# A change to a kernel

A Trainium2 kernel in raw Bass. Each change is traced through the code before it is run; then its result is given, and at the end why.

## The inputs

From the reference program:

~~~python
D_MODEL = 1024
BATCH = 1
SEQ = 256
DEPTH = 2
GRID_W = 64
CTX_LEN = 256
N_MIXERS = 2
N_ATTN_LAYERS = (DEPTH + N_MIXERS - 1) // N_MIXERS
N_RET_LAYERS = DEPTH // N_MIXERS
HEAD_DIM = 64
N_HEADS = D_MODEL // HEAD_DIM
N_KV_HEADS = N_HEADS // 4
GQA_GROUP = N_HEADS // N_KV_HEADS
WINDOW = 128
ATTN_BLOCK = 128
ATTN_PROJ = (N_HEADS + 2 * N_KV_HEADS) * HEAD_DIM
RET_HEADS = D_MODEL // 256
RET_QK_DIM = D_MODEL // RET_HEADS
RET_V_DIM = 2 * D_MODEL // RET_HEADS
RET_VWIDTH = 2 * D_MODEL
RET_CHUNK = 128
RET_PROJ = 2 * D_MODEL + 2 * RET_VWIDTH
D_FF = -(-8 * D_MODEL // (3 * 256)) * 256
ROPE_BASE = 10000.0
EPS = 1e-6
NEG_INF = -1e30
CHUNK = 64
WIN_CHUNKS = WINDOW // CHUNK
BAND = (WIN_CHUNKS + 1) * CHUNK
ATTN_WIDTH = D_MODEL // 2
N_Q_HEADS = ATTN_WIDTH // HEAD_DIM
N_KV_HEADS_2 = N_Q_HEADS // 4
KV_WIDTH = N_KV_HEADS_2 * HEAD_DIM
LRU_WIDTH = D_MODEL
LRU_BLOCKS = 16
LRU_BLOCK = LRU_WIDTH // LRU_BLOCKS
CONV_WIDTH = 4
LRU_C = 8.0
N_MEM = 256
def setup_inputs(seed=0):
    out = dict(first_inputs(seed))
    for name, value in second_inputs(seed + 1).items():
        if name != "x":
            out[name + "_2"] = value
    return out
def setup_inputs(seed=0):
    import zlib
    import numpy as np
    out = dict(_drawn_inputs(seed))
    spreads = {}
    factors = {'norm1_g': 6.348,
     'norm2_g': 5.336,
     'attn_q_norm': 8.0,
     'attn_k_norm': 8.0,
     'attn_sink': 8.0,
     'ret_gn_g': 8.0,
     'gate_bias_2': 3.754,
     'attn_sinks_2': 200.0,
     'lru_ba_2': 64.0,
     'lru_bx_2': 200.0,
     'mem_norm_2': 8.0,
     'ffn1_norm_2': 8.0,
     'w_attn_out_2': 12.498,
     'conv_w_2': 7.709,
     'conv_b_2': 64.0,
     'lru_wa_2': 8.0,
     'lru_wx_2': 24.435,
     'lru_lambda_2': 8.0,
     'ffn2_norm_2': 8.0,
     'w_lru_out_2': 2.852}
    for name, (base, spread) in spreads.items():
        noise = np.random.default_rng([zlib.crc32(name.encode()), seed]).standard_normal(out[name].shape)
        drawn = base * np.exp(spread * noise) if base else spread * noise
        out[name] = jnp.asarray(drawn.astype(out[name].dtype))
    for name, factor in factors.items():
        out[name] = (out[name] * factor).astype(out[name].dtype)
    return out
~~~

## The kernel

This version passes the check below. Parts that the changes do not touch are left out, as marked.

~~~python
from contextlib import ExitStack
import numpy as np
import concourse.bass as bass
from concourse import mybir
F32 = mybir.dt.float32
F32R = mybir.dt.float32r
ALU = mybir.AluOpType
ACT = mybir.ActivationFunctionType
P = 128
D = 1024
DC = D // P
S = 256
# ... lines 13 to 20 left out
HEADS, HD, GROUP = 16, 64, 4
# ... lines 22 to 24 left out
LAYERS2 = 2
ROPE_BASE = 10000.0
GRID_W = 64
def shape_constants():
    tok = np.arange(S)
# ... lines 30 to 32 left out
        half = axis // 2
# ... lines 34 to 65 left out
class Job:
# ... lines 67 to 80 left out
    def taken(self, l, it, b):
        return self.block(l, it, b) + 3
# ... lines 83 to 132 left out
LOWS1, LOWS2 = ("rg", "gu1"), ("gua", "gub")
HALVES1, HALVES2 = ("rwo", "dn1"), ("dna", "dnb")
# ... lines 135 to 137 left out
        return count(first[:first.index(name)])
    return count(first) + count(second[:second.index(name)]) + l * count(second)
def lows(name, l, it, b):
# ... lines 141 to 153 stand in the diff
    name = SIDE[0] if k < first.body * first.iters else SIDE[1]
    k -= 0 if name == SIDE[0] else first.body * first.iters
    return name, k // JOBS[name].body, k % JOBS[name].body
# ... lines 157 to 179 left out
GATE_B, CONV_W, FFN1_N, MIX_N, CONV_B, BA, BX, LAM, MEM_N, FFN2_N, CUR = 0, 24, 56, 64, 72, 80, 88, 96, 104, 112, 120
# ... lines 181 to 195 left out
def build(nc, a, out, const_at):
    J = JOBS
    st = ExitStack()
    with st:
# ... lines 200 to 208 left out
        xT = sb("xT", [P, DC, 2 * S])
        h_all = sb("h_all", [P, 2, DC, 2 * S], F32R)
        h_hi, h_lo = h_all[:, 0], h_all[:, 1]
        rows = sb("rows", [P, 2 * D])
        prm = sb("prm", [P, 4, P])
        cur = sb("cur", [P, CUR + 24])
# ... lines 215 to 217 left out
        ones = sb("ones", [P, P])
# ... lines 219 to 225 left out
        rstd = sb("rstd", [P, S])
# ... lines 227 to 282 left out
        nf_m = rows[:, 0:2 * D].rearrange("p (c t) -> p c t", t=S)
# ... lines 284 to 301 left out
        x_done = sem("x_done")
# ... lines 303 to 311 left out
        sq_ok = sem("sq_ok")
        sqb_ok = sem("sqb_ok")
        ss_ok = sem("ss_ok")
        std_ok, rstd_ok = sem("std_ok"), sem("rstd_ok")
        nf_ok, nh_ok, h_ok = sem("nf_ok"), sem("nh_ok"), sem("h_ok")
# ... lines 317 to 327 left out
        cur_ok, conv_ok, xch_ok, xc_ok, zero_ok = [sem(k) for k in ("cur_ok", "conv_ok", "xch_ok", "xc_ok", "zero_ok")]
# ... lines 329 to 365 left out
        def heads_second():
            bs = []
            for p in range(WH // 2):
                o, gs = o_ps[p % 2], []
                for n in range(2):
                    h, half = 2 * p + n, slice(64 * n, 64 * n + 64)
                    gs.append(dict(
                        q=[q_2[half, p, r * P:(r + 1) * P] for r in range(2)], k=k_d[half, h // 4, :], nk=S,
                        mask=[bias2[:, h % 4, r * S:(r + 1) * S] for r in range(2)], bias=h, sink=sink_l[:, h:h + 1],
                        scale=HD ** -0.5, v=[v_2[:, t, 64 * (h // 4):64 * (h // 4) + 64] for t in range(2)], pair=p,
# ... lines 376 to 390 left out
        def norm_sums(n, half):
            return wk[:, 2 if half else 3, 0:S]
# ... lines 393 to 530 left out
        def _(pool):
# ... lines 532 to 535 left out
            pool.dma_start(ones[:, :], const("ones")).then_inc(in_ones, 16)
# ... lines 537 to 552 left out
            pool.dma_start(soft_in[:, 0:8], a["ret_decay_logit"].rearrange("o d h -> o (d h)").broadcast_to((P, 8))).then_inc(in_prm, 16)
            pool.dma_start(sinks[:, 0:16], a["attn_sink"].broadcast_to((P, 16))).then_inc(in_prm, 16)
            pool.dma_start(sinks[:, 16:32], a["attn_sinks_2"].rearrange("l (o h) -> o (l h)", o=1).broadcast_to((P, 16))).then_inc(in_prm, 16)
# ... lines 556 to 563 left out
            pool.wait_ge(x_done, X_START)
            for n, name in enumerate(("ahead", "behind", "since")):
                pool.dma_start(rows[:, n * 512:(n + 1) * 512], const(name)).then_inc(in_tabs, 16)
            def both_squares(name):
                k = pooled_both(name, 0)
                for n in range(3):
                    pool.wait_ge(sqb_ok, squared_before(name, None) + n + 1)
                    for c in range(2):
# ... lines 572 to 575 left out
                        pool.tensor_tensor(sq_total, act_buf[:, c, :], sq_total if n else act_buf[:, 0, :], ALU.add).then_inc(both_ok, 1)
# ... lines 577 to 581 left out
            def pooled_squares(name, l=None):
# ... lines 583 to 585 left out
                pool.tensor_tensor(total, total, sq_of[:, 1], ALU.add).then_inc(pooled, 1)
                pool.wait_ge(sqb_ok, n0 + 3)
                pool.wait_ge(pooled, k + 1)
                pool.tensor_tensor(total, total, sq_of[:, 1], ALU.add).then_inc(pooled, 1)
                pool.wait_ge(pooled, k + 2)
                pool.tensor_tensor(total[:, 0], total[:, 0], total[:, 1], ALU.add).then_inc(pooled, 1)
# ... lines 592 to 597 stand in the diff
                pool.wait_ge(acc_free, J["kvlru"].done(l))
                pool.tensor_tensor(GI[:], GI[:], XC[:], ALU.mult).then_inc(gx_ok, 1)
                first, _, _ = attn_base("second", l)
                for h in range(WH):
                    if h == 2:
# ... lines 603 to 605 left out
                        pool.tensor_tensor(h_lo[:, :, S:2 * S], XC[:], h_hi[:, :, S:2 * S], ALU.subtract).then_inc(lru_done, 1)
# ... lines 607 to 611 left out
                for b in range(J["mem_out"].per):
                    pool.wait_ge(mgh_ok, 1 + b + l * 4)
                    pool.tensor_tensor(h_lo[:, 2 * b:2 * b + 2, S:2 * S], gates[:, 2 * b:2 * b + 2, :], h_hi[:, 2 * b:2 * b + 2, S:2 * S],
                                       ALU.subtract).then_inc(mg_done, 1)
# ... lines 616 to 618 left out
        def _(pe):
# ... lines 620 to 623 left out
            def product(name, l=None, hi=h_hi, lo=h_lo, tok=slice(0, S), rows_of=None, needs=None, normed=None, squared=False,
# ... lines 625 to 627 left out
                def one(it, start=0):
                    for p in range(start, job.body):
                        b, u = divmod(p, per)
                        if u == 0 and free and isinstance(it, int) and it == 0:
                            pe.wait_ge(acc_free, free[b])
                        elif u == 0:
                            slot_free(job, l, it, b)
                        if needs:
                            pe.wait_ge(*needs(u, b))
# ... lines 637 to 650 left out
                        else:
                            t = tok if not callable(tok) else tok(b)
                            for cb in range(2):
                                o = acc[:, b % 2, cb, 0:t.stop - t.start] if merged is None else acc[:, b % 2, cb, :]
                                for k in range(nk):
                                    kk = u * KCH + k
                                    if normed is not None and not isinstance(normed, tuple) and cb == 0 and b == 0:
                                        pe.wait_ge(h_ok, normed + kk + 1)
                                    if scaled is not None and isinstance(it, int) and cb == 0 and b == 0 and kk % 2 == 0:
                                        pe.wait_ge(y_ok_c, scaled + kk // 2 + 1)
# ... lines 661 to 676 left out
                if isinstance(normed, tuple):
                    slot_free(job, l, 0, 0)
                    for half in range(2):
                        t = slice(half * S, half * S + S)
                        for p in range(per):
                            if not half:
                                unit_ready(job, l, 0, p)
                            for cb in range(2):
                                for k in range(KCH):
                                    if cb == 0:
                                        pe.wait_ge(h_ok, normed[half] + p * KCH + k + 1)
# ... lines 688 to 714 left out
            def wide_product(name, l, it, tiles, banks, free):
                job = J[name]
                for u in range(2):
                    unit_ready(job, l, it, 2 * u + 1)
                    for n, r in enumerate(tiles):
                        if u == 0 and free[n]:
                            pe.wait_ge(acc_free, free[n])
# ... lines 722 to 727 left out
            def rv_product():
                job = J["rv"]
                for it in range(job.iters):
                    if it == 0:
                        free = [job.block(None, 0, 0) + 1, None, job.block(None, 0, 1) + 1, None]
                    elif it == 1:
                        free = [None] * 4
                    else:
                        free = [job.taken(None, it - 2, 0), None, job.taken(None, it - 2, 1), None]
# ... lines 737 to 754 left out
            def turn_chunk(name, c, dst):
                job = J[name]
                b = (c - (16 if name == "ada0b" else 0)) // 2
                pe.wait_ge(acc_free, job.taken(None, b // job.per, b % job.per))
                return pe.matmul(dst, ada_s[:, c * P:(c + 1) * P], sel[:, :], start=True, stop=True)
            def both_sums(name):
                pe.wait_ge(both_ok, pooled_both(name, 2))
                for half in range(2):
                    t = slice(half * S, half * S + S)
                    pe.wait_ge(sqb_ok, squared_before(name, None) + 4 + half)
                    for n, src in enumerate((sq_total[:, t], act_buf[:, 0, t], act_buf[:, 1, t])):
                        mm = pe.matmul(norm_sums(None, half), ones[:, :], src, start=(n == 0), stop=(n == 2))
                    mm.then_inc(ss_ok, 1)
            def pooled_sum(name, l=None):
                pe.wait_ge(pooled, pooled_before(name, l) + 3)
                pe.wait_ge(sqb_ok, squared_before(name, l) + 4)
# ... lines 771 to 781 stand in the diff
                for g in range(4):
                    if s is in_c:
                        pe.wait_ge(x_done, g + 1)
                    if s is in_m and g == 3:
                        pe.wait_ge(x_done, X_START + 1)
# ... lines 787 to 860 left out
            pe.wait_ge(x_done, X_START)
# ... lines 862 to 942 left out
                    turn_y(h - 1)
            turn_y(RH - 1)
            pe.wait_ge(z_ok, RH - 1)
# ... lines 946 to 962 stand in the diff
                slot_free(job, l, 0, 0)
                slot_free(job, l, 0, 1)
                for p in range(2):
                    unit_ready(job, l, 0, p)
                    for cb in range(2):
                        for k in range(KCH):
                            for i, (ws, xs) in enumerate(((w_hi, h_hi), (w_hi, h_lo), (w_lo, h_hi))):
# ... lines 970 to 994 left out
                def recurrence_out(i):
# ... lines 996 to 1005 left out
                    for k in range(half * KCH // 2, (half + 1) * KCH // 2):
                        for n, (ws, xs) in enumerate(((w_hi, h_hi), (w_hi, h_lo), (w_lo, h_hi))):
                            mm = pe.matmul(o, ws[:, p % SLOTS, k, c], xs[:, u * KCH + k, mem],
# ... lines 1009 to 1012 left out
                recurrence_out(-1)
                attention("second", heads_second(), l, recurrence_out)
                _, pair0, _ = attn_base("second", l)
# ... lines 1016 to 1022 stand in the diff
                    pe.wait_ge(fin_y, c + 1)
                    for r in range(2):
                        mm = pe.transpose(fin_ps[r][c // 4][:, (c % 4) * P:(c % 4 + 1) * P], fin_rows[:, c, r * P:(r + 1) * P], ident[:, :])
                        if c % 4 == 3:
                            mm.then_inc(fin_t, 1)
            def token_sums(srcs, first, last):
                for n, src in enumerate(srcs):
                    for r in range(2):
                        mm = pe.matmul(acc[:, 0, r, 0:2], src[:, r * P:(r + 1) * P], ones[:, 0:2], start=(first and n == 0),
# ... lines 1032 to 1035 left out
            pe.wait_ge(acc_free, job.taken(l, job.iters - 1, 0))
            pe.wait_ge(pooled, pooled_before("dnb", l) + 3)
            token_sums([sq_of[:, 0, 0, :]], True, False)
            pe.wait_ge(sqb_ok, squared_before("dnb", l) + 4)
# ... lines 1040 to 1042 left out
        def _(act):
# ... lines 1044 to 1059 left out
            def step(name, evac, l, it, p):
                job = J[name]
                if name == "kvlru" and p >= 2:
                    split_diag(job, l, p)
                else:
                    split(job, l, it, p)
# ... lines 1066 to 1079 left out
            def rest(name, evac, l=None, table=None, between=(), first=LAG):
                job, late = J[name], evac[1] if isinstance(evac, tuple) else None
                if table:
                    act.preload_act_table(table)
                for p in range(first, job.body):
                    step(name, evac, l, 0, p)
                    evacuate(name, evac, l, 0, p - LAG)
                def one(it):
                    for p in range(job.body):
                        step(name, evac, l, it, p)
                        if p < LAG:
                            evacuate(name, evac, l, it - 1, job.body + p - LAG)
                        else:
                            evacuate(name, evac, l, it, p - LAG)
                        if late and p == LAG:
                            late(l, it - 1)
                for n, other in enumerate(between):
                    if n:
                        one(n)
                    other()
                start = max(len(between), 1)
                if job.iters > start:
                    with act.Fori(start, job.iters) as it:
                        one(it)
            def tail(prev, evac, l=None):
                for p in range(LAG):
                    evacuate(prev, evac, l, J[prev].iters - 1, J[prev].body + p - LAG)
            def squares(n, half, x_from):
# ... lines 1108 to 1116 stand in the diff
                    act.wait_ge(h_ok, 8 * n)
                act.activation(normed_in(n, half)[:], xT[:, :, t], ACT.Square).then_inc(sq_ok, 1)
            def norm(n, half, x_from, shift=None, split_out=True, layer=0):
                squares(n, half, x_from)
                deviations(n, half, shift, split_out, layer)
            def deviations(n, half, shift=None, split_out=True, layer=0, between=None, then=None):
                t = slice(half * S, half * S + S)
                src = normed_in(n, half)
                deviation(n, half)
                if then:
# ... lines 1127 to 1133 stand in the diff
                        else:
# ... lines 1135 to 1140 stand in the diff
                    act.wait_ge(rstd_ok, n)
                act.activation(std[:], norm_sums(n, half), ACT.Sqrt, bias=eps[:, 0:1], scale=1.0 / D).then_inc(std_ok, 1)
            def pair_deviation(n):
                if n:
                    act.wait_ge(rstd_ok, n)
                for half, dst in enumerate((std, std_c)):
                    act.wait_ge(ss_ok, n + half + 1)
                    act.activation(dst[:], norm_sums(n + half, half), ACT.Sqrt, bias=eps[:, 0:1], scale=1.0 / D).then_inc(std_ok, 1)
            def pair_deviations(n, shift, layer=0, between=None):
                pair_deviation(n)
                pair_high(n, shift, layer, between)
            def pair_high(n, shift, layer=0, between=None, beside=None):
                for half in range(2):
                    if half and between:
                        between()
                    for c in range(DC):
                        act.wait_ge(nf_ok, (n + half) * 8 + c + 1)
                        act.activation(h_hi[:, c, half * S:half * S + S], normed_in(n + half, half)[:, c, :], ACT.Identity,
                                       bias=mod[:, layer, shift * 8 + c, half:half + 1]).then_inc(nh_ok, 1)
                        if beside:
                            beside(half, c)
            def squared_both(name):
                def evac(l, it, b):
# ... lines 1164 to 1166 left out
                    if n < 3:
                        act.wait_ge(acc_free, J[name].taken(l, it, b))
                        act.activation(act_buf[:], xT[:, 2 * n:2 * n + 2, :], ACT.Square).then_inc(sqb_ok, 1)
                        return
                    for half in range(2):
                        t = slice(half * S, half * S + S)
                        if half:
                            act.wait_ge(acc_free, J[name].taken(l, it, b))
                        else:
                            act.wait_ge(xres_ok, BOTH.index(name) + 1)
                        act.activation(act_buf[:, :, t], xT[:, 2 * n:2 * n + 2, t], ACT.Square).then_inc(sqb_ok, 1)
# ... lines 1178 to 1235 left out
            def scaled_high(name, n, gain_col):
                def evac(l, it, b):
                    k = it * J[name].per + b
                    act.wait_ge(acc_free, J[name].taken(l, it, b))
                    if gain_col is not None:
                        for c in range(2 * k, 2 * k + 2):
                            act.activation(h_hi[:, c, 0:S], xT[:, c, 0:S], ACT.Identity, scale=gain_col(c)).then_inc(yh_ok, 1)
                    if k >= 2:
                        act.wait_ge(pooled, pooled_before(name, l) + k - 1)
                    act.activation(sq_of[:, min(k, 1)], xT[:, 2 * k:2 * k + 2, 0:S], ACT.Square).then_inc(sqb_ok, 1)
                return evac
            def gain_in(l, col):
                return lambda c: prm[:, 1 + l, col + c:col + c + 1]
# ... lines 1249 to 1267 left out
            def gate_up_merged(name, n0, scaled):
                buf, up = act_buf[:, :, 0:S], act_buf[:, :, S:2 * S]
                def evac(l, it, b):
                    n = n0 + it + (l * 22 if l is not None else 0)
                    if b == 0:
                        act.wait_ge(hid_ok, n)
                        act.copy(buf, acc[:, 0, :, S:2 * S]).then_inc(low_ok, 1)
                    else:
                        act.copy(up, acc[:, 1, :, S:2 * S]).then_inc(low_ok, 1)
                        if scaled:
                            act.wait_ge(gz_ok, n - 21)
                        else:
                            act.wait_ge(acc_free, J[name].taken(l, it, 0))
                        act.activation(buf, buf, ACT.Silu).then_inc(ga_ok, 1)
                def late(l, it):
                    n = n0 + it + (l * 22 if l is not None else 0)
                    act.wait_ge(gm_ok, n - 10)
                    act.copy(hid_hi[:, bass.ts(it, 2), 0:S], buf).then_inc(hid_hi_ok, 1)
                return evac, late
# ... lines 1287 to 1307 left out
            def memk(l, it, b):
                act.copy(km[:, 2 * b:2 * b + 2, :], acc[:, b, :, 0:S]).then_inc(acc_free, 1)
            def memv(l, it, b):
                act.copy(vm[:, b, :], wk[:, b]).then_inc(acc_free, 1)
            def xr(l, it, b):
# ... lines 1313 to 1340 left out
            def mem_out(l, it, b):
                act.wait_ge(mg_ok, 1 + b + l * 4)
                act.copy(h_hi[:, 2 * b:2 * b + 2, S:2 * S], gates[:, 2 * b:2 * b + 2, :]).then_inc(mgh_ok, 1)
            act.wait_ge(setup, 2)
            act.wait_ge(prm_ok, 1)
            act.activation(c_act[:], prm[:, 0, C_COL:C_COL + 16], ACT.Silu).then_inc(c_ok, 1)
# ... lines 1347 to 1357 left out
            for c in range(10):
                if c == 8:
                    tail("kv0", kv0)
                act.wait_ge(acc_free, J["kv0"].taken(None, 0, 0) if c >= 8 else J["q0"].done())
                if c >= 2:
                    act.wait_ge(hss, c - 1)
                act.activation(sq_b[:, c % 2, :], qk[:, c, :], ACT.Square).then_inc(hsq, 1)
            act.wait_ge(hss, 10)
            act.wait_ge(sd_zero, 1)
            act.activation(sd_b[0:20, 0, :], wk[0:20, 0, :], ACT.Sqrt, bias=eps[0:20, 0:1], scale=1.0 / HD).then_inc(hstd, 1)
# ... lines 1368 to 1394 left out
            def decays(h):
# ... lines 1396 to 1398 left out
                act.activation(d[:, 2:4, :], since, ACT.Exp, scale=decay[:, 0, h:h + 1]).then_inc(dc_e, 1)
                if h:
                    act.wait_ge(d_ok, h)
                act.activation(back_c, since, ACT.Exp, scale=decay[:, 1, 4 + h:5 + h], bias=decay[:, 2, 4 + h:5 + h]).then_inc(dc_e, 1)
            def gn(h):
                for r in range(2):
                    act.wait_ge(mv_ok, 2 * h + r + 1)
                    act.activation(gstd[:, r:r + 1], mv[:, r, 1:2], ACT.Sqrt, bias=eps[:, 0:1]).then_inc(gs_ok, 1)
# ... lines 1407 to 1415 left out
            rest("rg", rg, None, ACT.Silu, [lambda: None] * J["rg"].iters)
# ... lines 1417 to 1422 left out
                if h < RH:
                    gn(h)
            rest("rwo", scaled_high("rwo", None, None), None, None, [lambda: None] * J["rwo"].iters)
# ... lines 1426 to 1445 stand in the diff
                head("memv", l, "memk", memk)
                act.preload_act_table(ACT.Sqrt)
                def memv_xr(c):
# ... lines 1449 to 1455 stand in the diff
                    act.wait_ge(conv_ok, 16 * g + 16 + l * 32)
                    act.copy(h_hi[:, 4 * g:4 * g + 4, S:2 * S], XC[:, 4 * g:4 * g + 4, :]).then_inc(xch_ok, 1)
                rest("yr", yr, l, ACT.Gelu_apprx_tanh, [lambda: conv_high(0), lambda: None])
                head("q", l, "yr", yr)
                act.preload_act_table(ACT.Sigmoid)
# ... lines 1461 to 1465 left out
                def a_squared():
                    act.wait_ge(acc_free, J["kvlru"].taken(l, 0, 3))
                    for c in range(DC):
                        act.activation(XR[:, c, 0:S], R[:, c, :], ACT.Exp, scale=cur[:, CUR + 8 + c:CUR + 9 + c]).then_inc(e2_ok, 1)
                def a_itself():
                    for c in range(DC):
                        act.activation(R[:, c, :], R[:, c, :], ACT.Exp, scale=cur[:, CUR + c:CUR + c + 1]).then_inc(e2_ok, 1)
                def multiplier():
                    act.wait_ge(cl_ok, 1 + l)
                    act.activation(XR[:, :, 0:S], XR[:, :, 0:S], ACT.Sqrt, scale=-1.0, bias=ones[:, 0:1]).then_inc(mu_ok, 1)
# ... lines 1476 to 1478 left out
                act.copy(h_hi[:, :, S:2 * S], XC[:]).then_inc(lruh_ok, 1)
                rest("cq", cq_e, l)
                head("lru_out", l, "cq", cq_e)
                def recurrence_out(i):
                    for k in range(OUT_UNITS + LAG):
                        it, p = divmod(k, J["lru_out"].body)
                        if k >= LAG and split_step(k) == i:
                            if k < OUT_UNITS:
                                step("lru_out", None, l, it, p)
                            else:
                                step("attn_out", None, l, 0, k - OUT_UNITS)
                attention("second", heads_second(), l, recurrence_out)
                rest("attn_out", None, l)
                head("mem_out", l, "attn_out", None)
                rest("mem_out", None, l)
# ... lines 1494 to 1507 stand in the diff
                else:
                    tail("dnb", into_a, l)
            act.wait_ge(fin_sum, 1)
            act.activation(gstd[:, :], acc[:, 0, :, 0], ACT.Sqrt, bias=eps[:, 0:1], scale=1.0 / D).then_inc(fin_std, 1)
            act.wait_ge(fin_rec, 1)
            for r in range(2):
                act.wait_ge(fin_t, r + 1)
                act.activation(rows[:, r * D:r * D + 512], fin_ps[r][0], ACT.Copy, scale=gstd[:, r:r + 1]).then_inc(fin_ok[r], 1)
        @block.vector
        def _(dve):
            def split(job, l, it, p):
                s, nk = p % SLOTS, job.unit_chunks[p]
                dve.wait_ge(hi_done, job.split(l, it, p) + 1)
                dve.tensor_tensor(w_lo[:, s, 0:nk, :], raw[:, s, 0:nk, :], w_hi[:, s, 0:nk, :], ALU.subtract).then_inc(lo_done, 1)
            def split_diag(job, l, p):
# ... lines 1523 to 1526 left out
                dve.tensor_tensor(lo[64:128, :, 64:128], src[64:128], hi[64:128, :, 64:128], ALU.subtract).then_inc(lo_done, 1)
# ... lines 1528 to 1531 left out
            def step(name, l, it, p):
                job = J[name]
                if name == "kvlru" and p >= 2:
                    split_diag(job, l, p)
                else:
                    split(job, l, it, p)
# ... lines 1538 to 1551 left out
            def rest(name, evac, l=None, between=(), first=LAG):
                job, late = J[name], evac[1] if isinstance(evac, tuple) else None
                for p in range(first, job.body):
                    step(name, l, 0, p)
                    evacuate(name, evac, l, 0, p - LAG)
                def one(it):
                    for p in range(job.body):
                        step(name, l, it, p)
                        if p < LAG:
                            evacuate(name, evac, l, it - 1, job.body + p - LAG)
                        else:
                            evacuate(name, evac, l, it, p - LAG)
                        if late and p == LAG:
                            late(l, it - 1)
                for n, other in enumerate(between):
                    if n:
                        one(n)
                    other()
                start = max(len(between), 1)
                if job.iters > start:
                    with dve.Fori(start, job.iters) as it:
                        one(it)
# ... lines 1574 to 1576 left out
            def norm(n, half, gain_of, shift=None, split_out=True, layer=0, between=None):
                deviation(n)
                dve.wait_ge(rstd_ok, n + 1)
                normed_chunks(n, half, gain_of, rstd, shift, split_out, layer, between)
# ... lines 1581 to 1586 stand in the diff
                    dve.reciprocal((rstd, rstd_c)[half][:], (std, std_c)[half][:]).then_inc(rstd_ok, 1)
                inverse(0)
                if before:
                    inverse(1)
                    before()
                for half, r in enumerate((rstd, rstd_c)):
                    if half and not before:
                        inverse(1)
                    dve.wait_ge(rstd_ok, n + half + 1)
                    normed_chunks(n + half, half, gain_of(half), r, shift, True, layer, beside and (lambda c: beside(half, c)))
                    if not half and between:
                        between()
            def normed_chunks(n, half, gain_of, r, shift, split_out, layer, between=None):
                t = slice(half * S, half * S + S)
                nf_n = normed_in(n, half)
                def normed(c):
                    dve.scalar_tensor_tensor(nf_n[:, c, :], xT[:, c, t], gain_of(c), r[:], ALU.mult, ALU.mult).then_inc(nf_ok, 1)
                def low(c):
                    dve.wait_ge(nh_ok, 8 * split_before(n) + c + 1)
                    if shift is not None:
                        dve.scalar_tensor_tensor(h_lo[:, c, t], nf_n[:, c, :], mod[:, layer, shift * 8 + c, half:half + 1], h_hi[:, c, t],
                                                 ALU.add, ALU.subtract).then_inc(h_ok, 1)
                    else:
                        dve.tensor_tensor(h_lo[:, c, t], nf_n[:, c, :], h_hi[:, c, t], ALU.subtract).then_inc(h_ok, 1)
# ... lines 1611 to 1618 left out
            def attention(which, blocks, l=None, beside=None):
# ... lines 1620 to 1622 left out
                for s in attn_steps(blocks):
                    if s < steps:
                        gs, _ = blocks[s // 2]
                        for n, G in enumerate(gs):
# ... lines 1627 to 1636 left out
                            dve.tensor_tensor_reduce(G["probs"][:, i % PROBS, 0:G["nk"]], sc_ps[n][:, 0:G["nk"]], G["mask"][s % 2], G["scale"],
                                                     -3.0e38, ALU.add, ALU.max, smx[:, c:c + 1]).then_inc(m_raw, 1)
# ... lines 1639 to 1647 left out
                    if 0 <= t < steps:
                        gs, _ = blocks[t // 2]
                        for j in (2 * t, 2 * t + 1):
                            k = j % 8
                            dve.wait_ge(p_ok, first * 2 + 2 * j + 2)
                            dve.tensor_tensor(sden[:, k:k + 1], ssum[:, k:k + 1], ses[:, k:k + 1], ALU.add).then_inc(den_ok, 1)
# ... lines 1654 to 1664 left out
                    if q is not None:
                        for pair, o, hi, lo in blocks[q][1]:
                            dve.wait_ge(o_hi_ok, pair0 + pair + 1)
                            dve.tensor_tensor(lo, o, hi, ALU.subtract).then_inc(o_done, 1)
# ... lines 1669 to 1710 left out
            def residual2(factor, bpi, n, gain_col):
                def evac(l, it, b):
                    k = it * bpi + b
                    x = xT[:, 2 * k:2 * k + 2, 0:S]
                    dve.scalar_tensor_tensor(x, acc[:, b % 2, :, 0:S], factor, x, ALU.mult, ALU.add)\
                        .then_inc(acc_free, 1)
                    if gain_col is not None:
                        scaled_low(n, gain_col, k)
                return evac
            def residual2_merged(name, factor, bpi, n, gain_col):
                def evac(l, it, b):
                    k = it * bpi + b
                    x = xT[:, 2 * k:2 * k + 2, 0:S]
                    dve.scalar_tensor_tensor(x, acc[:, b % 2, :, 0:S], factor, x, ALU.mult, ALU.add).then_inc(half_ok, 1)
                    dve.wait_ge(half_ok, halves(name, l, it, b))
                    dve.scalar_tensor_tensor(x, acc[:, b % 2, :, S:2 * S], factor, x, ALU.mult, ALU.add).then_inc(acc_free, 1)
                    if gain_col is not None:
                        scaled_low(n, gain_col, k)
                return evac
# ... lines 1730 to 1739 left out
            def gate_up_merged(name, n0, scaled):
                buf, up = act_buf[:, :, 0:S], act_buf[:, :, S:2 * S]
                scale = rstd[:].unsqueeze(1).broadcast_to((P, 2, S))
                def evac(l, it, b):
                    n = n0 + it + (l * 22 if l is not None else 0)
                    part = up if b else buf
                    dve.wait_ge(low_ok, lows(name, l, it, b))
                    dve.tensor_tensor(part, acc[:, b, :, 0:S], part, ALU.add).then_inc(acc_free, 1)
                    dve.wait_ge(acc_free, J[name].taken(l, it, b))
                    if scaled:
                        dve.tensor_tensor(part, part, scale, ALU.mult).then_inc(gu_ok if b else gz_ok, 1)
                    if b:
                        if scaled:
                            dve.wait_ge(gu_ok, n - 21)
                        dve.wait_ge(ga_ok, n - 10)
                        dve.tensor_tensor(buf, buf, up, ALU.mult).then_inc(gm_ok, 1)
                def late(l, it):
                    n = n0 + it + (l * 22 if l is not None else 0)
                    dve.wait_ge(hid_hi_ok, n + 1)
                    dve.tensor_tensor(hid_lo[:, bass.ts(it, 2), 0:S], buf, hid_hi[:, bass.ts(it, 2), 0:S], ALU.subtract).then_inc(hid_ok, 1)
                return evac, late
# ... lines 1761 to 1854 left out
            for c in range(11):
# ... lines 1856 to 1861 left out
                if c:
# ... lines 1863 to 1868 left out
                    dve.tensor_tensor(qk[:, n, 0:S], rot_b[:, b % 2, 0, :], rot_b[:, b % 2, 1, :], ALU.add).then_inc(hqk, 1)
# ... lines 1870 to 1912 left out
            def decays(h):
# ... lines 1914 to 1925 left out
                dve.tensor_tensor(d[:, 2:4, :], d[:, 2:4, :], back_c, ALU.add).then_inc(d_ok, 1)
# ... lines 1927 to 1936 left out
            for h in range(RH + 2):
# ... lines 1938 to 1975 left out
                if h >= 2:
                    dve.wait_ge(zh_ok, g + 1)
                    dve.tensor_tensor(z_lo[:, 4 * g:4 * g + 4, :], z, z_hi[:, 4 * g:4 * g + 4, :], ALU.subtract).then_inc(z_done, 1)
            rest("rwo", residual_merged("rwo", 1, 2, 2))
            head("gu1", None, "rwo", residual_merged("rwo", 1, 2, 2))
            turned_in(8, 1, [wk[:, 0], wk[:, 1], wk[:, 2], wk[:, 0]])
# ... lines 1982 to 1994 stand in the diff
                                .rearrange("p o h -> p (o h)")).then_inc(cur_ok, 1)
                dve.wait_ge(cur_ok, 3 + l * 3)
                def gain_in(col):
                    return lambda c: cur[:, col + c:col + c + 1]
                deviation(n0)
# ... lines 2000 to 2006 stand in the diff
                dve.memset(w_diag[:].bitcast(F32), 0.0).then_inc(zero_ok, 1)
                rest("memk", None, l)
                head("memv", l, "memk", None)
                def memv_xr(c):
                    if c == 1:
# ... lines 2012 to 2018 stand in the diff
                    for i in range(4):
                        c, before = 4 * g + i, 16 * g + 4 * (w - 1) + i + 1 + l * 32
                        src, tap = XR[:, c, 1 + w:1 + w + S], cur[:, CONV_W + 8 * w + c:CONV_W + 8 * w + c + 1]
                        if w == 0:
                            ins = dve.tensor_scalar(XC[:, c, :], src, tap, cur[:, CONV_B + c:CONV_B + c + 1], ALU.mult, ALU.add)
                        else:
                            dve.wait_ge(conv_ok, before)
                            ins = dve.scalar_tensor_tensor(XC[:, c, :], src, tap, XC[:, c, :], ALU.mult, ALU.add)
                        ins.then_inc(conv_ok, 1)
                def conv_low(g):
                    dve.wait_ge(xch_ok, 2 * l + g + 1)
                    dve.tensor_tensor(h_lo[:, 4 * g:4 * g + 4, S:2 * S], XC[:, 4 * g:4 * g + 4, :], h_hi[:, 4 * g:4 * g + 4, S:2 * S],
                                      ALU.subtract).then_inc(xc_ok, 1)
# ... lines 2032 to 2066 left out
                def scan():
                    dve.wait_ge(e2_ok, 16 + l * 16)
                    dve.wait_ge(b_ok, 2 + l * 2)
                    for c in range(DC):
                        dve.tensor_tensor_scan(XR[:, c, 0:S], R[:, c, :], GI[:, c, :], 0.0, ALU.mult, ALU.add).then_inc(scan_ok, 1)
# ... lines 2072 to 2077 left out
                def recurrence_out(i):
                    for k in range(OUT_UNITS + LAG):
                        it, p = divmod(k, J["lru_out"].body)
                        if k >= LAG and split_step(k) == i:
                            if k < OUT_UNITS:
                                step("lru_out", l, it, p)
                            else:
                                step("attn_out", l, 0, k - OUT_UNITS)
                        if k < OUT_UNITS and p % 2 and min(4 * k + 3, 4 * OUT_UNITS - 2) == i:
                            block_done(J["lru_out"], l, it, p // 2)
                            branch(1)(l, it, p // 2)
                attention("second", heads_second(), l, recurrence_out)
                rest("attn_out", branch(0), l)
# ... lines 2091 to 2104 stand in the diff
                    head("gua", l + 1, "dnb", into_a)
                else:
                    tail("dnb", into_a, l)
            dve.wait_ge(fin_std, 1)
# ... lines 2109 to 2133 left out
~~~

## The check

Each version is built for the chip and then run in the instruction-level simulator with its race detector on. The run must end, and the outputs must be finite and agree with the reference within bounds. A version can fail by a data race, a semaphore race, a deadlock, NaN or inf, wrong values, a read of memory that it has not written, or a refusal by the build. The simulator fills memory that was never written with NaN and refuses most reads of bytes that still belong to an earlier tile. The race detector takes semaphore waits and drains, with what follows from them, as order. Queue order serves between TensorE's matmuls and transposes, except in the row-tile case below; on another engine it does not order a compute instruction's write after an earlier compute instruction's read, whatever the distance. It also counts as data races, when nothing orders them, two engines on one PSUM bank and 32-partition quadrant, reads included; two matmuls from different row tiles of one tiling mode into one bank and quadrant; and two Pool instructions in which different Q7 cores both read or both write the same 16 partitions, the cores being counted from each operand's start partition. A wait on an engine's compute instruction covers its earlier compute instructions. Most reads of SBUF or PSUM bytes last written under another tensor's name are refused, padding included.

## Change 1, to the kernel above

~~~diff
--- before.py
+++ after.py
@@ -141,13 +141,20 @@
     return blocks_before(name, l, LOWS1, LOWS2) + it * JOBS[name].per + b + 1
 def halves(name, l, it, b):
     return blocks_before(name, l, HALVES1, HALVES2) + it * JOBS[name].per + b + 1
-NORMS1 = 7
-NORM_LAST = NORMS1 + 4 * LAYERS2
+SPLITS1 = 7
+NORM_MEM = 7
+NORMS1 = 8
+def norm_at(l, k):
+    return NORMS1 + 3 * l + k
+def split_of_layer(l, k):
+    return SPLITS1 + 2 * l + k
 def split_before(n):
-    return n if n <= NORMS1 else NORMS1 + 2 * ((n - NORMS1) // 4) + max((n - NORMS1) % 4 - 1, 0)
+    return n if n <= SPLITS1 else split_of_layer((n - NORMS1) // 3, 1)
+def normed_before(n):
+    return n if n <= SPLITS1 else SPLITS1 + (n - NORMS1) // 3
 def scaled_before(n):
-    return 4 * (2 * ((n - NORMS1) // 4) + (n - NORMS1) % 4 // 3)
-X_START, X_MEM = 8, 12
+    return 4 * (2 * ((n - NORMS1) // 3) + (n - NORMS1) % 3 // 2)
+X_START, X_MEM, X_MEM_NORM = 8, 12, 13
 SIDE = ("ada0b", "ada1")
 def side_unit(k):
     first = JOBS[SIDE[0]]
@@ -592,6 +599,9 @@
             pool.wait_ge(d_ok, RH)
             tokens(rows, a["mem_2"], in_m)
             pooled_squares("rwo")
+            for k, n in enumerate((4, 2)):
+                pool.wait_ge(sq_ok, 3 + k)
+                pool.tensor_tensor(nf_m[:, 0:n, :], nf_m[:, 0:n, :], nf_m[:, n:2 * n, :], ALU.add).then_inc(sq_ok, 1)
             pooled_squares("dn1")
             for l in range(LAYERS2):
                 pooled_squares("dna", l)
@@ -771,11 +781,16 @@
                 for n, src in enumerate((sq_of[:, 0, 0, :], sq_of[:, 1, 0, :], sq_of[:, 1, 1, :])):
                     mm = pe.matmul(norm_sums(None, 0), ones[:, :], src, start=(n == 0), stop=(n == 2))
                 mm.then_inc(ss_ok, 1)
-            def norm(n, half, l=None):
-                pe.wait_ge(sq_ok, n + 1 if l is None else 3 + l)
+            def norm(n, half):
+                pe.wait_ge(sq_ok, n + 1)
                 src, dst = normed_in(n, half), norm_sums(n, half)
                 for c in range(DC):
                     mm = pe.matmul(dst, ones[:, :], src[:, c, :], start=(c == 0), stop=(c == DC - 1))
+                mm.then_inc(ss_ok, 1)
+            def memory_sums():
+                pe.wait_ge(sq_ok, 5)
+                for c in range(2):
+                    mm = pe.matmul(norm_sums(NORM_MEM, 1), ones[:, :], nf_m[:, c, :], start=(c == 0), stop=(c == 1))
                 mm.then_inc(ss_ok, 1)
             def turn_in(src, s, banks):
                 pe.wait_ge(s, 32)
@@ -946,17 +961,17 @@
             product("rwo", merged=z_all, needs=lambda u, b: (z_done, u + 1), squared=True)
             turn_in(rows, in_m, [wk[:, 0], wk[:, 1], wk[:, 2], wk[:, 0]])
             product("gu1", normed=8 * 6, merged=h_all)
+            memory_sums()
             product("dn1", merged=hid_all, needs=lambda u, b: (hid_ok, 11 + min(2 * u + 2, 11)))
             mem = slice(S, 2 * S)
             for l in range(LAYERS2):
-                n0 = NORMS1 + l * 4
+                n0 = norm_at(l, 0)
                 product("gua", l, scaled=scaled_before(n0), sums=("dnb", l - 1) if l else ("dn1",), merged=h_all)
-                norm(n0 + 1, 1, l)
                 product("dna", l, merged=hid_all, needs=lambda u, b: (hid_ok, 22 + min(2 * u + 2, 11) + l * 22))
-                product("memk", l, tok=mem, needs=lambda u, b: (h_ok, 8 * split_before(n0 + 2)))
+                product("memk", l, tok=mem, needs=lambda u, b: (h_ok, 8 * split_of_layer(l, 1)))
                 pooled_sum("dna", l)
                 wide_product("memv", l, 0, range(2, 4), [wk[:, 0], wk[:, 1]], [None, None])
-                product("xr", l, normed=8 * split_before(n0 + 2), free=[J["memk"].taken(l, 0, b) for b in range(2)])
+                product("xr", l, normed=8 * split_of_layer(l, 1), free=[J["memk"].taken(l, 0, b) for b in range(2)])
                 product("yr", l)
                 product("q", l)
                 job = J["kvlru"]
@@ -1016,7 +1031,7 @@
                 product("attn_out", l, needs=lambda u, b: (o_done, pair0 + PAIRS_WIN + (PAIRS_MEM if b else 0)))
                 product("mem_out", l, hi=h_hi[:, 4:8, :], lo=h_lo[:, 4:8, :])
                 product("w_out", l, tok=mem, needs=lambda u, b: (mg_done, 2 * u + 2 + l * 4))
-                product("gub", l, scaled=scaled_before(n0 + 3), sums=("w_out", l), merged=h_all)
+                product("gub", l, scaled=scaled_before(n0 + 2), sums=("w_out", l), merged=h_all)
                 product("dnb", l, merged=hid_all, needs=lambda u, b: (hid_ok, 33 + min(2 * u + 2, 11) + l * 22))
             def turn_rows(cs):
                 for c in cs:
@@ -1108,9 +1123,7 @@
                 t = slice(half * S, half * S + S)
                 act.preload_act_table(ACT.Sqrt)
                 act.wait_ge(*x_from)
-                if n > NORMS1:
-                    act.wait_ge(h_ok, 8 * split_before(n))
-                elif half:
+                if half:
                     if n > 1:
                         act.wait_ge(h_ok, 8 * (n - 1))
                 elif n:
@@ -1127,7 +1140,7 @@
                     then()
                 if split_out:
                     for c in range(DC):
-                        act.wait_ge(nf_ok, 8 * split_before(n) + c + 1)
+                        act.wait_ge(nf_ok, 8 * normed_before(n) + c + 1)
                         if shift is not None:
                             act.activation(h_hi[:, c, t], src[:, c, :], ACT.Identity, bias=mod[:, layer, shift * 8 + c, half:half + 1])\
                                 .then_inc(nh_ok, 1)
@@ -1135,6 +1148,16 @@
                             act.copy(h_hi[:, c, t], src[:, c, :]).then_inc(nh_ok, 1)
                         if between:
                             between(c)
+            def memory_squares():
+                act.wait_ge(x_done, X_MEM)
+                act.activation(nf_m[:], xT[:, :, S:2 * S], ACT.Square).then_inc(sq_ok, 1)
+            def memory_high(l, between):
+                act.wait_ge(x_done, X_MEM_NORM)
+                act.wait_ge(cur_ok, 3 + l * 3)
+                for c in range(DC):
+                    act.activation(h_hi[:, c, S:2 * S], xT[:, c, S:2 * S], ACT.Identity, scale=cur[:, MEM_N + c:MEM_N + c + 1])\
+                        .then_inc(nh_ok, 1)
+                    between(c)
             def deviation(n, half):
                 act.wait_ge(ss_ok, n + 1)
                 if n:
@@ -1426,20 +1449,21 @@
             act.preload_act_table(ACT.Sqrt)
             head("gu1", None, "rwo", scaled_high("rwo", None, None))
             deviations(6, 0, 3, layer=1)
-            rest("gu1", gate_up_merged("gu1", 11, False), None, ACT.Silu)
+            rest("gu1", gate_up_merged("gu1", 11, False), None, ACT.Silu, [memory_squares])
             head("dn1", None, "gu1", gate_up_merged("gu1", 11, False))
+            act.preload_act_table(ACT.Sqrt)
+            deviation(NORM_MEM, 1)
             into_a = scaled_high("dn1", NORMS1, gain_in(0, FFN1_N))
             rest("dn1", into_a, None, None, [lambda: None] * J["dn1"].iters)
             head("gua", 0, "dn1", into_a)
             for l in range(LAYERS2):
-                n0 = NORMS1 + l * 4
+                n0 = norm_at(l, 0)
                 act.preload_act_table(ACT.Sqrt)
                 deviation(n0, 0)
                 rest("gua", gate_up_merged("gua", 22, True), l, ACT.Silu)
-                squares(n0 + 1, 1, (x_done, X_MEM))
                 head("dna", l, "gua", gate_up_merged("gua", 22, True))
-                deviations(n0 + 1, 1, between=lambda c: step("dna", None, l, 0, 2 + c // 2) if c in (2, 4) else None)
-                into_mix = scaled_high("dna", n0 + 2, None)
+                memory_high(l, lambda c: step("dna", None, l, 0, 2 + c // 2) if c in (2, 4) else None)
+                into_mix = scaled_high("dna", n0 + 1, None)
                 rest("dna", into_mix, l, None, [lambda: None] * J["dna"].iters, first=5)
                 head("memk", l, "dna", into_mix)
                 rest("memk", memk, l)
@@ -1449,7 +1473,7 @@
                     if c in (3, 5, 7):
                         step("xr", None, l, 0, (c - 3) // 2)
                         evacuate("memv", memv, l, 0, (c - 3) // 2 + 1)
-                deviations(n0 + 2, 0, between=memv_xr, then=lambda: step("memv", None, l, 0, 3))
+                deviations(n0 + 1, 0, between=memv_xr, then=lambda: step("memv", None, l, 0, 3))
                 rest("xr", xr, l)
                 head("yr", l, "xr", xr)
                 def conv_high(g):
@@ -1494,14 +1518,14 @@
                 for p in range(SLOTS):
                     step("w_out", None, l, 0, p)
                     mem_out(l, 0, p)
-                into_b = scaled_high("w_out", n0 + 3, gain_in(l, FFN2_N))
+                into_b = scaled_high("w_out", n0 + 2, gain_in(l, FFN2_N))
                 rest("w_out", into_b, l, None, [lambda: None] * J["w_out"].iters, first=SLOTS)
                 head("gub", l, "w_out", into_b)
                 act.preload_act_table(ACT.Sqrt)
-                deviation(n0 + 3, 0)
+                deviation(n0 + 2, 0)
                 rest("gub", gate_up_merged("gub", 33, True), l, ACT.Silu)
                 head("dnb", l, "gub", gate_up_merged("gub", 33, True))
-                into_a = scaled_high("dnb", n0 + 4, gain_in(l + 1, FFN1_N) if l + 1 < LAYERS2 else None)
+                into_a = scaled_high("dnb", n0 + 3, gain_in(l + 1, FFN1_N) if l + 1 < LAYERS2 else None)
                 rest("dnb", into_a, l, ACT.Sqrt if l + 1 == LAYERS2 else None, [lambda: None] * J["dnb"].iters)
                 if l + 1 < LAYERS2:
                     head("gua", l + 1, "dnb", into_a)
@@ -1581,6 +1605,17 @@
             def deviation(n):
                 dve.wait_ge(std_ok, n + 1)
                 dve.reciprocal(rstd[:], std[:]).then_inc(rstd_ok, 1)
+            def memory_norm():
+                deviation(NORM_MEM)
+                dve.wait_ge(rstd_ok, NORM_MEM + 1)
+                x = xT[:, :, S:2 * S]
+                dve.tensor_tensor(x, x, rstd[:].unsqueeze(1).broadcast_to((P, DC, S)), ALU.mult).then_inc(x_done, 1)
+            def memory_low(l, between):
+                for c in range(DC):
+                    dve.wait_ge(nh_ok, 8 * split_of_layer(l, 0) + c + 1)
+                    dve.scalar_tensor_tensor(h_lo[:, c, S:2 * S], xT[:, c, S:2 * S], cur[:, MEM_N + c:MEM_N + c + 1],
+                                             h_hi[:, c, S:2 * S], ALU.mult, ALU.subtract).then_inc(h_ok, 1)
+                    between(c)
             def pair_norm(n, gain_of, shift, layer=0, before=None, between=None, beside=None):
                 def inverse(half):
                     dve.wait_ge(std_ok, n + half + 1)
@@ -1982,13 +2017,14 @@
             norm(6, 0, gain_at(1, 1)(0), 3, layer=1)
             rest("gu1", gate_up_merged("gu1", 11, False))
             head("dn1", None, "gu1", gate_up_merged("gu1", 11, False))
+            memory_norm()
             def gain_of(l, col):
                 return lambda c: prm[:, 1 + l, col + c:col + c + 1]
             into_a = residual_merged("dn1", 1, 5, 2, lambda k: scaled_low(NORMS1, gain_of(0, FFN1_N), k))
             rest("dn1", into_a, None, [lambda: None] * J["dn1"].iters)
             head("gua", 0, "dn1", into_a)
             for l in range(LAYERS2):
-                n0 = NORMS1 + l * 4
+                n0 = norm_at(l, 0)
                 dve.tensor_copy(cur[:, 0:CUR], prm[:, bass.ds(l + 1, 1), 0:CUR].rearrange("p o n -> p (o n)")).then_inc(cur_ok, 1)
                 dve.tensor_copy(cur[:, CUR:CUR + 16], lam_s[:, bass.ds(l, 1)].rearrange("p o w c -> p (o w c)")).then_inc(cur_ok, 1)
                 dve.tensor_copy(sink_l[:], sinks[:, 16:32].rearrange("p (l h) -> p l h", l=2)[:, bass.ds(l, 1), :]
@@ -2000,7 +2036,7 @@
                 dve.wait_ge(rstd_ok, n0 + 1)
                 rest("gua", gate_up_merged("gua", 22, True), l)
                 head("dna", l, "gua", gate_up_merged("gua", 22, True))
-                norm(n0 + 1, 1, gain_in(MEM_N), between=lambda c: step("dna", l, 0, 2 + c // 2) if c in (2, 4) else None)
+                memory_low(l, lambda c: step("dna", l, 0, 2 + c // 2) if c in (2, 4) else None)
                 into_mix = residual2_merged("dna", 0.5, 2, None, None)
                 rest("dna", into_mix, l, [lambda: None] * J["dna"].iters, first=5)
                 head("memk", l, "dna", into_mix)
@@ -2012,7 +2048,7 @@
                         step("memv", l, 0, 3)
                     if c in (4, 6, 7):
                         step("xr", l, 0, (c - 3) // 2)
-                norm(n0 + 2, 0, gain_in(MIX_N), between=memv_xr)
+                norm(n0 + 1, 0, gain_in(MIX_N), between=memv_xr)
                 def conv(g, w):
                     if w == 0:
                         dve.wait_ge(acc_free, J["xr"].taken(l, g, 1))
@@ -2091,14 +2127,14 @@
                 head("mem_out", l, "attn_out", branch(0))
                 rest("mem_out", branch(2), l)
                 head("w_out", l, "mem_out", branch(2))
-                into_b = residual2(1.0, 2, n0 + 3, gain_of(l, FFN2_N))
+                into_b = residual2(1.0, 2, n0 + 2, gain_of(l, FFN2_N))
                 rest("w_out", into_b, l, [lambda: None] * J["w_out"].iters)
                 head("gub", l, "w_out", into_b)
-                deviation(n0 + 3)
-                dve.wait_ge(rstd_ok, n0 + 4)
+                deviation(n0 + 2)
+                dve.wait_ge(rstd_ok, n0 + 3)
                 rest("gub", gate_up_merged("gub", 33, True), l)
                 head("dnb", l, "gub", gate_up_merged("gub", 33, True))
-                into_a = residual2_merged("dnb", 0.5, 2, n0 + 4, gain_of(l + 1, FFN1_N)) if l + 1 < LAYERS2 else \
+                into_a = residual2_merged("dnb", 0.5, 2, n0 + 3, gain_of(l + 1, FFN1_N)) if l + 1 < LAYERS2 else \
                     residual2_last("dnb", 0.5, 2)
                 rest("dnb", into_a, l, [lambda: None] * J["dnb"].iters)
                 if l + 1 < LAYERS2:
~~~

### Trace

1. Hunks in order.
- Constants: `NORMS1` 7→8, `NORM_MEM = 7`, `SPLITS1 = 7`, three norms per layer. `split_before` and `scaled_before` are rewritten, `normed_before` and `X_MEM_NORM = 13` are new, and `NORM_LAST` is gone.
- Pool: two in-place adds on `nf_m` (in `rows`), with `sq_ok`.
- PE: `norm` loses its layer form. `memory_sums` reads `nf_m` chunks 0 and 1, writes `wk[:, 2]` and increments `ss_ok`.
- PE body: `memory_sums()` after gu1, the per-layer memory norm removed, and the `h_ok` and scaled counts renamed.
- Act: `squares` simplified, nf_ok count changed, `memory_squares` and `memory_high` added.
- Act body: squares inside gu1, `deviation(NORM_MEM, 1)` after the dn1 head, `memory_high` in dna, later norms renumbered.
- DVE: `memory_norm` (in place on `xT[:, :, S:2 * S]`) and `memory_low`, placed and renumbered likewise.

2. `sq_ok`. The old PE wait was `n + 1 if l is None else 3 + l`, so two increments precede layer 0's. `memory_squares` makes it 3. Pool waits 3, adds `nf_m[:, 0:4]` and `nf_m[:, 4:8]`, and makes it 4. It then waits 4, adds 0:2 and 2:4, and makes it 5. PE waits 5 and sums c=0,1, which covers all eight chunks. The old per-layer increments of `sq_ok` went with `squares(n0 + 1, ...)`, so no other increment can meet these waits.

3. Does the Act write of `nf_m` hit `rows` while PE still transposes the memory tokens? `act.wait_ge(x_done, X_MEM)` is 12, reached when DVE has copied all four transposed groups out of `wk`, so the transposes have completed. The DMA write of `rows` precedes them through `pe.wait_ge(s, 32)`. The constants formerly in `rows` are released by `pool.wait_ge(d_ok, RH)`. Closed.

4. Pool legality. The adds are SBUF only, fp32, all starting at partition 0, so each Q7 core keeps to its own 16 partitions. The read-after-write between the two adds is covered by the wait on 4. Pool reaches these adds after `pooled_squares("rwo")`, whose squares Act issues no later than the gu1 head, before `memory_squares`. No cycle there.

5. `rest("gu1", ..., [memory_squares])`: n=0 skips `one`, runs the function, and `start = max(1, 1) = 1`. Before it was `max(0, 1) = 1`. Loop trips are unchanged and match DVE's. `Square` runs under the Silu table; the Trainium skill (ScalarE: Activation LUTs) lists square in the cheapest budget and says cheap functions fill every set, while the back end loads what is missing.

6. `memory_sums` writes `norm_sums(NORM_MEM, 1)` = `wk[:, 2, 0:S]`. The previous users of that bank are the transposes and DVE's copy out, ordered by x_done 12 → Act → Pool → PE. The reader is `deviation(NORM_MEM, 1)`, with the same half and so the same bank. Later PE writes there come after PE waits for `lo_done`, which DVE raises after its own waits for `hi_done` on Act steps issued after that Sqrt. A wait on an engine's compute instruction covers its earlier compute instructions. No bank conflict.

7. `ss_ok`, `std_ok`, `rstd_ok`. Norms 0..6 give 7. Memory is n=7: Act waits ss_ok 8 and rstd_ok 7, DVE waits std_ok 8, and rstd_ok becomes 8. Layer 0 has n0=8 (waits 9), mix 9 (10), ffn2 10 (11). Layer 1 has n0=11 (12), 12 (13), 13 (14). PE increments per layer: gua's sums, `pooled_sum("dna")`, gub's sums, which is three. Matches.

8. Deadlock at the memory norm? Act waits ss_ok 8 after the dn1 head, where its last gu1 evacuations are already issued. PE needs only those, the earlier units and sq_ok 5. DVE enters `memory_norm` after its own dn1 head. Act's `rstd_ok` 7 came with norm 6. No engine waits on something issued behind its own wait.

9. `rstd` write-after-read on DVE. Norm 6 read `rstd` in `normed`; `low` waited `nh_ok`, which Act raised after `nf_ok`, so those reads are ordered. The new product reads `rstd`; the next write is `deviation(8)`, behind std_ok 9. That comes from ss_ok 9, and PE by then has waited for dn1/gua `lo_done` increments from DVE splits issued after the product. Covered. `std` is protected by Act's rstd_ok waits, 8 for n=8.

10. In-place `xT[:, :, S:2 * S]`. The writers before are DVE's copies (x_done 12), and the reader before is Act's Square. Both lie upstream of std_ok 8 through sq_ok and ss_ok. `dve.wait_ge(rstd_ok, NORM_MEM + 1)` = 8 orders the reciprocal. The printed residuals write only `0:S`. The data stayed live across layers before, and a normalised copy now does so, written once outside the layer loop. The values are therefore not normalised twice.

11. `nh_ok`/`h_ok`. Seven splits give 56. Layer 0: memory 57..64, mix 65..72. `split_of_layer(0,0)`=7 and `(0,1)`=8. Layer 1: 9 and 10, that is 73..80 and 81..88. `split_before(9)`: (1)//3=0 → 8. `split_before(12)`: 4//3=1 → 10. memk waits h_ok 64 or 80, after memory's low parts; xr starts at 64+1 or 80+1. Right.

12. `nf_ok`. The memory norm no longer increments it. Mix in layer 0 gives 57..64 and in layer 1 gives 65..72. `normed_before(9)`=7 → 56+c+1; `normed_before(12)`=7+4//3=8 → 64+c+1. For n=6 it is 6, as before. This was the count most likely to hang, and it agrees.

13. `scaled_before`: n=8→0, 10→4·(2//2)=4, 11→8, 13→4·(2+1)=12. Four increments per scaled norm in turn: dn1, w_out, dnb, w_out. Right.

14. Layer 1's `memory_high` overwrites `h_hi[:, c, S:2 * S]`, last read by w_out in PE. Is that read finished? Act's w_out evacuation waited `acc_free`, raised by DVE after the blocks. `cur_ok` 3+3l also puts DVE's earlier reads in front. `memory_low` overwrites `h_lo` behind `nh_ok`, so behind Act's same order; Pool's `mg_done` write was waited for by PE. The `cur` gain: DVE waits `cur_ok, 3 + l * 3` itself, and Act now does as well. Three increments per layer are printed. Next layer's rewrite of `cur` follows DVE's `nh_ok` waits, which cover the Act reads in `memory_high`.

15. Removed blocks. Act's `squares` held a Sqrt preload; mix's `deviation` still follows the preload after the memv head. PE's `norm` held a wait on Act that ordered `wk[:, 3]` reuse by `pooled_sum("dna")`. Act's read in `deviation(n0, 0)` now lies before the gua splits that PE waits for through DVE's `lo_done`, so that is ordered. The dna steps 3 and 4 keep their place at c=2 and c=4 on both engines, and `first=5` is unchanged.

16. Values. Act writes the gain times `xT`, and DVE subtracts that from the same product, so hi + lo reproduces g·x·rstd. `scale=1.0 / D` and eps apply once. The body of `normed_in` and any hidden use of `NORM_LAST` are left out; nothing printed depends on either wrongly.

17. Weighing. Every printed count agrees on the first and last layer. The riskiest new access is the in-place product on `xT`'s memory half, closed by `dve.wait_ge(std_ok, n + 1)` at 8, which lies behind Act's squares. The nf_ok/nh_ok split comes next, closed by `normed_before`. The forecast is a pass, with residual doubt in the omitted helpers.

Verdict before the run: it passes the check (chance of passing: 87 in 100).

### Result

The version passed the check. It also gave the right result on a Trainium2 chip.

## Why change 1 passed

A near version deadlocked:

~~~text
DeadlockException: Deadlock detected!
simulate(): machine quiescent with 63 timeline(s) still parked — deadlock:
  core 0 I-13649: parked on SemWait { wait: SyncWait { sync_type: semaphore, id: 164, ant_name: Some("nf_ok"), wait_mode: sem_ge_imm, wait_value: Some(65), wait_reg: None }, receive_overhead_ns: 8 }
  core 0 I-17614: parked on SemWait { wait: SyncWait { sync_type: semaphore, id: 165, ant_name: Some("nh_ok"), wait_mode: sem_ge_imm, wait_value: Some(65), wait_reg: None }, receive_overhead_ns: 7 }
[cut]
~~~

From that version to this one:

~~~diff
--- before.py
+++ after.py
@@ -151,4 +151,6 @@
 def split_before(n):
     return n if n <= SPLITS1 else split_of_layer((n - NORMS1) // 3, 1)
+def normed_before(n):
+    return n if n <= SPLITS1 else SPLITS1 + (n - NORMS1) // 3
 def scaled_before(n):
     return 4 * (2 * ((n - NORMS1) // 3) + (n - NORMS1) % 3 // 2)
@@ -1139,5 +1141,5 @@
                 if split_out:
                     for c in range(DC):
-                        act.wait_ge(nf_ok, 8 * split_before(n) + c + 1)
+                        act.wait_ge(nf_ok, 8 * normed_before(n) + c + 1)
                         if shift is not None:
                             act.activation(h_hi[:, c, t], src[:, c, :], ACT.Identity, bias=mod[:, layer, shift * 8 + c, half:half + 1])\
~~~

The easiest place to break was Act's wait on `nf_ok`. After the change, the memory half still splits into high and low parts, so it still raises `nh_ok` and `h_ok`. It no longer runs `normed`, so it raises no `nf_ok`. The counts therefore diverge from layer 0 on.

Seven splits leave `nf_ok` at 56. Layer 0's mix norm is n = 9 and raises 57 to 64. This version waits `8 * normed_before(n) + c + 1`, with `normed_before(9)` = 7, so the first wait is 57. For n = 12 it is 65, matching layer 1.

The near version used `split_before(9)` = 8, so Act waited for 65. DVE raises `nf_ok` only to 58 before it needs Act, as its `low(0)` waits `nh_ok` 8 * 8 + 1 = 65, which only Act's copy behind its parked wait would raise. The message shows exactly these two waits, `nf_ok` 65 and `nh_ok` 65. That is a cycle.

The rule comes from the code: a threshold must count the increments that its own semaphore receives. The normalised memory itself is written once, by `memory_norm`, ordered after Act's squares through `std_ok` 8.

The trace in hindsight. The forecast was right. Step 12 decided it: it separated `nf_ok` from `nh_ok`, computed 57 for n = 9 and 65 for n = 12, and named this as the count most likely to hang. The near version's message confirms that. Step 17 ranked the in-place product on `xT` above it, yet still named `normed_before` as the line that closes the split. Steps 6, 9 and 15 rest partly on PE's `lo_done` waits inside `unit_ready`, whose body is left out, and step 16 on `normed_in`. The pass settles for the simulator the doubts about `rstd` and the `wk` banks; the chip run shows the right result.

To carry over. When a change removes one producer stage but keeps the following ones, recount each semaphore's thresholds separately; a shared index helper that served both `nf_ok` and `nh_ok` may now fit only one of them.
